# A change to a kernel

A Trainium2 kernel in raw Bass for eight cores. Each change is traced through the code before it is run; then its result is given, and at the end why.

## The inputs

From the reference program:

~~~python
D_MODEL = 1024
BATCH = 4
SEQ = 4096
DEPTH = 1
CHUNK = 64
LEFT_CHUNKS = 8
BAND = (LEFT_CHUNKS + 1) * CHUNK
D_MIX = D_MODEL
D_ATTN = D_MIX // 2
HEAD_DIM = 64
N_HEADS = D_ATTN // HEAD_DIM
D_CONV = D_MIX - D_ATTN
CONV_GROUPS = 8
CONV_WIDTH = 31
MAX_REL = 128
D_FF = 2816
D_IN = 3 * D_ATTN + 2 * D_CONV
EPS = 1e-6
NEG_INF = -1e30
kernel_name = "hymba_conformer_chunk_attn_conv_block"
def setup_inputs(seed: int = 0) -> dict:
    key = jax.random.key(seed)
    ks = jax.random.split(key, 20)
    L = DEPTH
    f32 = jnp.float32
    def normal(k, shape, scale):
        return jax.random.normal(k, shape, f32) * scale
    def gain(k, shape):
        return 1.0 + 0.02 * jax.random.normal(k, shape, f32)
    return {
        "x": jax.random.normal(ks[0], (BATCH, SEQ, D_MODEL), f32),
        "ffn1_norm": gain(ks[1], (L, D_MODEL)),
        "ffn1_gate": normal(ks[2], (L, D_MODEL, D_FF), D_MODEL ** -0.5),
        "ffn1_up": normal(ks[3], (L, D_MODEL, D_FF), D_MODEL ** -0.5),
        "ffn1_down": normal(ks[4], (L, D_FF, D_MODEL), D_FF ** -0.5),
        "mix_norm": gain(ks[5], (L, D_MODEL)),
        "w_in": normal(ks[6], (L, D_MODEL, D_IN), D_MODEL ** -0.5),
        "rel_bias": normal(ks[7], (L, 2 * MAX_REL + 1, N_HEADS), 0.1),
        "dw_kernel": normal(ks[8], (L, CONV_WIDTH, D_CONV), CONV_WIDTH ** -0.5),
        "dw_bias": normal(ks[9], (L, D_CONV), 0.02),
        "conv_ln_g": gain(ks[10], (L, D_CONV)),
        "conv_ln_b": normal(ks[11], (L, D_CONV), 0.02),
        "w_out": normal(ks[12], (L, D_MIX, D_MODEL), D_MIX ** -0.5),
        "ffn2_norm": gain(ks[13], (L, D_MODEL)),
        "ffn2_gate": normal(ks[14], (L, D_MODEL, D_FF), D_MODEL ** -0.5),
        "ffn2_up": normal(ks[15], (L, D_MODEL, D_FF), D_MODEL ** -0.5),
        "ffn2_down": normal(ks[16], (L, D_FF, D_MODEL), D_FF ** -0.5),
        "final_norm": gain(ks[17], (D_MODEL,)),
    }
~~~

## The kernel

This version passes the check below. Parts that the changes do not touch are left out, as marked.

~~~python
import numpy as np
from collections import namedtuple
from contextlib import ExitStack
import concourse.bass as bass
import concourse.mybir as mybir
from concourse.bass_utils import run_bass_kernel_spmd
F32 = mybir.dt.float32
BF16 = mybir.dt.bfloat16
AF = mybir.ActivationFunctionType
ALU = mybir.AluOpType
D = 1024
DFF = 2816
EPS = 1e-6
HALF = [(0, 12), (12, 10)]
CS_GAIN = 0
CS_DWB = 32
CS_LNG = 64
CS_LNB = 96
CS_RB = 128
CS_N = 136
CC_U = 5
CC_S = 0
CC_I = 80 * CC_U
CC_O = CC_I + 128
CC_N = CC_O + 128
C2_N = 80 * (16 - CC_U)
FB = [[[(1, 2, 0), (1, 2, 0)], [(3, 4), (3, 4)]], [[(0, 1, 2), (1, 2)], [(3, 4), (3, 4)]]]
COLS = [[(384, 512), (0, 512), (0, 512), (0, 512), (0, 512)], [(0, 512), (0, 512), (0, 512), (0, 512), (0, 384)]]
OWN = [(1, 2), (3, 4)]
XS = [0, 1, 2, 0, 1]
HS = [0, 1, 2, 0, 2]
KS = [0, 1, 2, 0, 1]
CSTEPS = [(144, 128), (128, 112)]
CFRONT = [(16, 0), (0, 0)]
HIST = 4
TABLES = 4
RAW = [(1, 2), (0, 1, 2)]
CONVS = [[3,3],[2,3]]
AFFINE = [[(3,),(3,)],[(3,),(3,)]]
ENDS = [((0, 256), (256, 512)), ((0, 256), (256, 384))]
STEPS = [
    ([(-1, 0, 512, 0)], (0, 128, 256), (448,)),
    ([(0, 0, 512, 0)], (0, 256, 128), ()),
    ([(-4, 0, 128, 0), (-2, 0, 384, 128)], None, (64, 448)),
    ([(-3, 0, 256, 0), (2, 256, 512, 256)], (256, 512, 128), (192,)),
    ([(3, 384, 512, 0), (1, 128, 512, 128)], (0, 384, 0), ()),
]
STEPS_FRONT = [
    ([(-1, 0, 512, 0)], (0, 128, 256), (448,)),
    ([(0, 0, 512, 0)], (0, 256, 128), ()),
    ([(1, 128, 512, 128)], (128, 384, 128), ()),
    ([(2, 256, 512, 256)], (256, 512, 128), ()),
    ([(3, 384, 512, 0)], (0, 128, 128), ()),
]
STEPS_SHORT = [
    ([(-1, 0, 384, 0)], (0, 128, 256), ()),
    ([(0, 0, 384, 0)], (0, 256, 128), ()),
    ([(-4, 0, 128, 0), (-2, 0, 384, 128)], None, (64, 448)),
    ([(-3, 0, 256, 0), (2, 256, 384, 256)], (256, 384, 128), (192,)),
    ([(1, 128, 384, 128)], (128, 384, 128), ()),
]
def steps_of(part, b):
    if part == 0 and b == 1:
        return STEPS_FRONT
    if part == 1 and b == 4:
        return STEPS_SHORT
    return STEPS
def step_columns(pieces):
    return min(c for _, _, _, c in pieces), max(c + q1 - q0 for _, q0, q1, c in pieces)
def width(part, b):
    return COLS[part][b][1] - COLS[part][b][0]
def blk(b):
    return (b - 1) % 2
ADDED = {(0, 0, 3): 7, (0, 0, 4): 4, (0, 2, 2): 4, (0, 2, 4): 4, (0, 1, 1): 6, (0, 1, 3): 6, (0, 3, 1): 6, (0, 3, 3): 6,
         (1, 0, 2): 4, (1, 0, 3): 7, (1, 0, 4): 4, (1, 2, 2): 4, (1, 2, 4): 4, (1, 1, 1): 6, (1, 1, 3): 6, (1, 3, 1): 6,
         (1, 3, 3): 6}
LAG = 2
EARLY = [[4,4],[4,6]]
AHEAD = [[7, 7], [4, 4]]
SHARE = [[[3, 2, 2, 2], [3, 2, 2, 2]], [[3, 3, 3, 3], [2, 2, 1, 1]]]
SPOTS = [4, 4, 1, 3, 0, 2]
def attention_plan(front, bs, ahead, fill):
    out = []
    steps = [(0, 0, 0)] * front + [(b, j, s) for b in bs for j in range(4) for s in range(5)]
    last = [s == (4 if b > 0 else 0) for b, j, s in steps]
    nq = 0
    def scores(upto):
        nonlocal nq
        while nq < min(upto, len(steps)):
            out.append(("qk",) + steps[nq])
            nq += 1
    scores(2)
    out += ahead
    late = None
    for e in range(len(steps) + LAG + 5):
        k = e - LAG
        if e < len(steps):
            out.append(("ex",) + steps[e])
            out.append(("em",) + steps[e])
        if late is not None and e == late[2] + 2:
            out.append(("nl",) + late[:2])
        if late is not None and e == late[2] + 3:
            out += [("nx",) + late[:2], ("at",) + late[:2]]
            late = None
        if 0 <= k < len(steps) and last[k]:
            out.append(("pv",) + steps[k])
            late = steps[k][:2] + (e,)
            out.append(("oc",) + late[:2])
            scores(e + 3)
            out += fill[k]
        elif 0 <= k < len(steps):
            scores(e + 3)
            out.append(("pv",) + steps[k])
            out += fill[k]
        else:
            scores(e + 3)
    return out
def added(part, w, b):
    return ADDED.get((part, w, b), 0)
def make_plan(part):
    P = []
    fa, fb, fc = FB[part][0][0]
    def gu(f, b, pc, f2):
        if part == 0 and b == 0 and f2 == 1:
            return
        P.append(("gu", f, b, pc, f2))
        taken(f, b, pc, f2)
    def taken(f, b, pc, f2):
        if f == 0 and b in RAW[part]:
            P.extend([("gx", f, b, pc, f2), ("gs", f, b, pc, f2), ("gy", f, b, pc, f2), ("gm", f, b, pc, f2)])
        else:
            P.extend([("gs", f, b, pc, f2), ("gm", f, b, pc, f2)])
    def sq(w, b, *kcs):
        for k in kcs:
            P.append(("sq", w, b, k))
            if 0 < k < added(part, w, b):
                P.append(("sa", w, b, k))
    def st(w, b, *kcs):
        P.extend(("st", w, b, k) for k in kcs if k >= added(part, w, b) - 1)
    def rs(w, b):
        P.append(("rs", w, b))
    def ap(w, b, *kcs):
        P.extend(("ap", w, b, k) for k in kcs)
    def ffn(sb, f):
        bs = FB[part][sb][f]
        if sb == 0 and f == 0:
# ... lines 147 to 195 left out
            for pc in range(3 if part == 1 else 0):
                for f2 in range(2):
                    gu(0, fc, pc, f2)
            first = 3
        elif f == 0:
            u = 0
# ... lines 202 to 220 left out
            for pc in range(3):
                for f2 in range(2):
# ... lines 223 to 225 left out
                    u += 1
            first = 3
        else:
            nb = bs[1]
# ... lines 230 to 239 left out
            gu(1, bs[0], 1, 1)
            front = len(bs) == 3
            for pc in range(2):
                for f2 in range(2):
                    if front and pc == 0:
                        sq(2, 0, *range(4 * f2, 4 * f2 + 4))
                    gu(1, nb, pc, f2)
                    if front and pc == 0:
                        st(2, 0, *range(4 * f2, 4 * f2 + 4))
                    if front and pc == 0 and f2 == 1:
                        rs(2, 0)
                    if front and pc == 1 and f2 == 0:
                        ap(2, 0, *range(8))
            for pc in range(2 if front else 0):
                for f2 in range(2):
                    gu(1, 0, pc, f2)
            first = 2
        for hf, (f0, nf) in enumerate(HALF):
            for pc in range(f0 // 2, (f0 + nf) // 2):
                if pc < first:
                    continue
                for b in bs:
# ... lines 262 to 269 left out
            else:
                last_down(sb, f, [(b,) for b in bs] if len(bs) == 2 else [(1,), (2,), (0,)] if part == 1 else [(1, 0), (2,)])
    def dn(f, b, hf, dg, dm2):
        if part == 0 and b == 0 and dm2 == 0:
            return
        P.append(("dn", f, b, hf, dg, dm2))
        P.append(("rr", f, b, hf, dg, dm2))
# ... lines 277 to 295 left out
    def last_down(sb, f, groups):
# ... lines 297 to 302 left out
        for gi, group in enumerate(groups):
# ... lines 304 to 308 left out
            for i in range(6):
# ... lines 310 to 316 left out
                if i == 0:
                    for a in done:
                        st(nw, a, 6, 7)
                        rs(nw, a)
                behind = len(done) == 2 or (done == (1,) and nw == 3)
                if not behind or i > 0:
                    for b in group:
# ... lines 324 to 326 left out
                if 1 <= i <= 4:
                    n = len(aps) // 4
                    for a, k in aps[n * i - n:n * i]:
                        ap(nw, a, k)
# ... lines 331 to 337 left out
        def stats(n):
            nonlocal k
            for t, i in norm[k:k + n]:
                P.append(("th", t, i))
                if (t, i) == (0, 7):
                    P.append(("rt", 0))
            k += n
# ... lines 345 to 374 left out
    def uc(b, c):
        P.extend([("uc", b, c), ("us", b, c), ("um", b, c)])
    def mix(sb):
        b0, b1 = OWN[sb]
        late = 0 if sb == 0 and part == 1 else b1
        sq(1, late, 6, 7)
        P.append(("uc", b0, 0))
        st(1, late, 6, 7)
        rs(1, late)
        ap(1, late, 0, 1, 2)
        P.extend([("uv", b0, 0), ("us", b0, 0), ("um", b0, 0)])
        ap(1, late, 3, 4, 5)
        uc(b0, 1)
        ap(1, late, 6, 7)
        if sb == 1:
            P.append(("hc",))
        if sb == 1 or part == 0:
            uc(b0, 2)
        tb = [("tb", sb, n) for n in range(TABLES)]
        if sb == 0 and part == 0:
# ... lines 395 to 400 left out
            uc(0, 2)
            P.append(tb[1])
            uc(b0, 3)
            uc(b1, 3)
            P.append(tb[2])
        elif sb == 0:
            uc(b1, 0)
            uc(b1, 1)
            uc(0, 0)
            P.append(("mv", sb, 0))
            uc(b0, 2)
            P.append(tb[0])
            uc(b1, 2)
            uc(0, 2)
            P.append(tb[1])
            uc(b0, 3)
            uc(b1, 3)
            P.append(tb[2])
        else:
            uc(b1, 0)
            uc(b1, 1)
            P.append(("mv", sb, 0))
            P.append(tb[0])
            uc(b1, 2)
            P.append(tb[1])
            uc(b0, 3)
            P.append(tb[2])
            uc(b1, 3)
        P.append(("mv", sb, 1))
        P.extend(tb[3:])
        if sb == 0:
            P.append(("hs",))
        front = 1 if part == 0 and sb == 0 else 0
        later = [(b1, which, j) for which in (1, 0) for j in range(4)]
        later += [(b1, 2, j) for j in range(width(part, b1) // 128)]
        early = later[:EARLY[part][sb]]
        later = later[len(early):]
        keys = [(b0, 1, j) for j in range(4)] + early[:4]
        rest = [(b0, 0, j) for j in range(4)] + [(b0, 2, j) for j in range(4)] + early[4:]
        if front:
            pj = [(0, 1, j) for j in range(4)] + keys
            pj += [x for j in range(4) for x in (rest[j], (0, 0, j))] + [(0, 2, 3)] + rest[4:]
        elif sb == 0:
            pj = [(0, 1, j) for j in range(4)] + keys + rest[:4] + [(0, 2, j) for j in range(4)] + rest[4:]
        else:
            pj = keys + rest
        n = 0
        ln = 0
        done = 0
        for k, g in enumerate(pj):
            P.extend([("pj",) + g + (4 + k % 4, 0), ("pj",) + g + (4 + k % 4, 1)])
            small = front and g[0] == 0
            P.append(("pe",) + g + (1 if n < 16 or small or k >= len(pj) - 3 else (k + 1) % 2,))
            if n == 16 and not small:
                if ln == 0:
                    P.extend([("cx", sb, 14), ("cx", sb, 15), ("lm", sb), ("lr", sb)])
                    norm = norm_pieces(sb)
                    groups = sum(not (front and x[0] == 0) for x in pj[k + 1:])
                else:
                    upto = min(len(norm), -(-len(norm) * ln // groups))
                    P.extend(x for piece in norm[done:upto] for x in piece)
                    done = max(done, upto)
                ln += 1
            for _ in range(0 if k < (3 if front else 1) else 1 if small else CONVS[part][sb]):
                if n < 16:
                    conv(sb, n)
                    n += 1
        P.extend(x for piece in norm[done:] for x in piece)
        P.append(("co", sb))
        fill = [[] for _ in range(42)]
        ahead = []
        places = [-1] * AHEAD[part][sb]
        for pair, n in enumerate(SHARE[part][sb]):
            places += sorted(front + 5 * pair + SPOTS[i] for i in range(n))
        for k, g in enumerate(later):
            for piece in range(2):
                e = places[2 * k + piece]
                at = ahead if e < 0 else fill[e]
                at.append(("pj",) + g + (6 + k % 2, piece))
            at.append(("pe",) + g + (1,))
        for d in range(8):
            fill[front + 22 + 2 * d].append(("wo", b0, d, (4, 5, 6, 7), 6 + d % 2))
            fill[front + 23 + 2 * d] += [("wo", b0, d, (0, 1, 2, 3), 6 + d % 2), ("wr", b0, d, 6 + d % 2)]
        fill[front + 39] += [("sq", 2, b0, k) for k in range(4)]
        P.extend(attention_plan(front, (b0, b1), ahead, fill))
        for d in range(3):
            P.append(("wo", b1, d, (4, 5, 6, 7, 0, 1, 2), d))
            if d == 1:
                st(2, b0, 0, 1, 2, 3)
                sq(2, b0, 4, 5, 6, 7)
        for d in range(3):
            P.extend([("wo", b1, d, (3,), d), ("wr", b1, d, d)])
        st(2, b0, 4, 5, 6, 7)
        rs(2, b0)
        k = 0
        for d in range(3, 8):
            P.append(("wo", b1, d, (4, 5, 6, 7, 0, 1, 2, 3), d % 4))
            n = (1, 2, 1, 2, 1)[d - 3]
            ap(2, b0, *range(k, k + n))
            k += n
            P.append(("wr", b1, d, d % 4))
            if front:
                for d2 in ((0,), (1, 2), (3,), (4, 5), (6, 7))[d - 3]:
                    P.extend([("wo", 0, d2, (4, 5, 6, 7, 0, 1, 2, 3), 4 + d2 % 2), ("wr", 0, d2, 4 + d2 % 2)])
        ap(2, b0, 7)
    def norm_pieces(sb):
        out = []
        for i in range(4):
            out += [[("ls", sb, i)], [("lx", sb, i)]]
            if i > 0:
                out[-2].append(("lc", sb, i - 1))
            if i in AFFINE[part][sb]:
                out.append([("lg", sb, i)])
            elif CFRONT[part][sb]:
                out[-1].append(("lg", sb, i))
        return out + [[("lc", sb, 3)]]
    def conv(sb, n):
        P.extend([("cv", sb, n), ("ce", sb, n), ("cb", sb, n)])
        if n + TABLES < 16:
            P.append(("tb", sb, n + TABLES))
        P.append(("cd", sb, n))
        if n >= 2:
            P.append(("cx", sb, n - 2))
# ... lines 524 to 543 left out
PLANS = [make_plan(part) for part in range(2)]
def sb_of(b):
    return 0 if b < 3 else 1
Programs = namedtuple("Programs", "pe act dve pool sp")
def build_nc():
    nc = bass.Bass("TRN2", target_bir_lowering=False)
    def din(name, shape):
        return nc.dram_tensor(name, list(shape), F32, kind="ExternalInput").ap()
# ... lines 552 to 561 left out
    gmv_d = [[nc.dram_tensor("gmv%d%d" % (sb, i), [128 * 2368], BF16).ap() for i in range(2)] for sb in range(2)]
    cmv_d = [nc.dram_tensor("cmv%d" % sb, [128, 8, 512], BF16).ap() for sb in range(2)]
    cmvM_d = nc.dram_tensor("cmvM", [128, 8, 64], BF16).ap()
    xm_d = nc.dram_tensor("xm", [128, 8, 128], F32).ap()
    part_d = nc.dram_tensor("part", [1, 1], mybir.dt.int32, kind="ExternalInput").ap()
    yout_d = nc.dram_tensor("yout", [5, 128, 4096], F32, kind="ExternalOutput").ap()
    with ExitStack() as es:
        def sb_t(name, shape, dt):
            return es.enter_context(nc.sbuf_tensor(name, list(shape), dt))
        def sem(name):
            return es.enter_context(nc.semaphore(name))
# ... lines 573 to 576 left out
        V = sb_t("V", [128, 3, 4, 4, 192], BF16)
# ... lines 578 to 581 left out
        E = sb_t("E", [128, 8, 384], BF16)
# ... lines 583 to 590 left out
        sp2 = [es.enter_context(nc.psum_tensor("psS%d" % i, [128, 2, 512], F32)) for i in range(2)]
        pso = [es.enter_context(nc.psum_tensor("psO%d" % i, [128, 512], F32)) for i in range(4)]
        ps = [sp2[0][:, 0, :], sp2[0][:, 1, :], sp2[1][:, 0, :], sp2[1][:, 1, :]] + [t[:, :] for t in pso]
        def carve(off, nbytes, dt):
            a = scr[:, off // 4:(off + nbytes) // 4]
            return a if dt is F32 else a.bitcast(dt)
        AT = carve(0, 36864, BF16).rearrange("p (b f t) -> p b f t", b=3, f=12)
# ... lines 598 to 606 left out
        PN = 6
# ... lines 608 to 660 left out
        a_pj = sem("a_pj")
# ... lines 662 to 695 left out
        def program(part):
            PLAN = PLANS[part]
            N = {}
            count = {}
            for it in PLAN:
# ... lines 701 to 707 left out
                key = it
                if kind == "pj":
                    if it[5] == 1:
                        N[it[:4]] = count.get("pj", 0)
                        count["pj"] = count.get("pj", 0) + 1
                    continue
                if kind in ("pe", "wr"):
# ... lines 715 to 724 left out
            SQUARES = [it for it in PLAN if it[0] in ("sq", "sh")]
            def norm_n(w, b):
                return N["rs", w, b]
            def rstd_of(i):
                return sums[:, 0, :] if i == 2 else rstd[:, i % 2, :]
            UNIT = {N[it]: it for it in PLAN if it[0] in ("gu", "uc")}
            def gate_bank_free(h, u):
                if u >= 2 and ("gx",) + UNIT[u - 2][1:] in N:
                    h.wait_ge(v_gx, N[("gx",) + UNIT[u - 2][1:]] + 1)
                elif u >= 2:
                    h.wait_ge(v_pr, u - 1)
            def up_bank_free(h, u):
                if u >= 2 and ("gy",) + UNIT[u - 2][1:] in N:
                    h.wait_ge(v_gy, N[("gy",) + UNIT[u - 2][1:]] + 1)
                elif u >= 2:
                    h.wait_ge(v_pr, u - 1)
            def gate_of(u):
                return second[:, u - 2, :] if u in (2, 3) else tmp[:, u % 2, :]
            def up_done(u):
                return 2 * u + 2 if u > 1 else u + 3
            def gate_done(u):
                return 2 * u + 1 if u > 1 else u + 1
            first_of = FB[part][0][0][0]
            front_of = FB[part][0][0][1]
            def wd(b):
                return width(part, b)
            def by_chunk(flat, n):
                return flat[:, 0:32 * n].rearrange("p (h c t) -> p h c t", h=8, c=4)
            def by_half(flat, n):
                return flat[:, 0:32 * n].rearrange("p (i h c t) -> p i h c t", i=2, h=8, c=2)
# ... lines 755 to 759 left out
            def unit_sums(sb, n0, n1):
                n = 2 * csteps[sb]
                if n0 < cunits[sb]:
                    flat = acc[sb][:, n0 * n:n1 * n]
                else:
                    flat = accM[:, (n0 - cunits[sb]) * n:(n1 - cunits[sb]) * n]
                return flat.rearrange("p (r t) -> p r t", t=csteps[sb])
            def sums_of(sb, i):
                n0, n1, k = 4 * i, 4 * i + 4, cunits[sb]
                return [unit_sums(sb, a, b) for a, b in ((n0, min(n1, k)), (max(n0, k), n1)) if a < b]
            def kept(sb, n):
                m = 4 * csteps[sb]
                i = n % ckept[sb]
                return cbl[:, i * m:(i + 1) * m].rearrange("p (i r t) -> p i r t", i=2, r=2)
            def hidden(f, b, kc):
                if part == 0 and b == 0 and f == 1:
                    return hM[:, kc // 2, kc % 2, :]
                return hb[:, HS[b], kc, COLS[part][b][0]:COLS[part][b][1]]
            def resid(f, b, kc):
                if part == 0 and b == 0 and f == 1:
                    return xM[:, kc, :]
                return xres[:, XS[b], kc, COLS[part][b][0]:COLS[part][b][1]]
            def tiles(b):
                return range(COLS[part][b][0] // 128, COLS[part][b][1] // 128)
            def squares_free(h, q):
                key = SQUARES[q]
                if key[0] == "sq" and key[3] < added(part, key[1], key[2]) - 1:
                    h.wait_ge(v_sa, N["sa", key[1], key[2], max(key[3], 1)] + 1)
                else:
                    h.wait_ge(st_mm, N[("st" if key[0] == "sq" else "th",) + key[1:]] + 1)
            def end_chunk(i):
                return (i + 2) % 8
            for i in range(6):
                N["dn", 1, 4, 1, 1 + i // 2, i % 2] = N["dh", i, 1]
            def query(b, j):
                return qM[:, j, :] if b == 0 else qT[:, blk(b), j, 0:wd(b)]
            def evac(h, key):
                key = ("pe",) + key
                h.wait_ge(a_pj if N[key + ("by",)] == "pea" else v_pj, N[key] + 1)
            GU_LOADS = []
            D_LOADS = []
            GU_FREE = []
            D_FREE = []
            for sb in range(2):
                b0, b1 = OWN[sb]
                for f in range(2):
                    GU_LOADS += [wgu_d[f][i] for i in range(11)]
# ... lines 807 to 810 left out
                    if f == 0:
                        GU_LOADS += [win_d[i] for i in range(5)] + [wout_d[i] for i in range(2)]
                        GU_FREE += [(pr_mm, 2 * (N["uc", b1, c] + 1)) for c in (1, 3)]
                        GU_FREE += [(pj_mm, N["pj", b1, which, tiles(b1)[-1] if which == 2 else 3] + 1)
                                    for which in (1, 0, 2)]
                        GU_FREE += [(wo_mm, N["wo", 0 if part == 0 and sb == 0 else b1, d] + 1) for d in (3, 7)]
            GU_SB = 29
            def gu_at(sb, f, pc):
                return GU_SB * sb + 18 * f + pc
            def gu_wait(h, p):
                h.wait_ge(s_gu[p % 3], 16 * (p // 3 + (p % 3 > 0)))
            def d_wait(h, p):
                h.wait_ge(s_d[p % 3], 16 * (p // 3 + 1))
            def d_buf(p):
                if p % 3 == 2:
                    return gP[:, 0:3072]
                return dr[:, (p % 3) * 3072:(p % 3 + 1) * 3072]
            def values(slot, tt):
                return V[:, slot, tt, :, :].rearrange("p j (x d) -> p j x d", x=3)[:, :, 0:3:2, :]
            def key_tile(b, m):
                return (KS[b - 1], m + 4) if m < 0 else (KS[b], m)
            def pe(h):
                seen = set()
                def first(*key):
                    new = key not in seen
                    seen.add(key)
                    return new
                h.wait_ge(v_set, 1)
                for it in PLAN:
# ... lines 840 to 843 left out
                    elif kind == "st":
                        w, b, kc = it[1:]
                        i = norm_n(w, b)
                        bank = 6 + i % 2
                        n = added(part, w, b)
                        if kc == max(n - 1, 0):
# ... lines 850 to 855 left out
                        else:
                            h.wait_ge(a_sq, N["sq", w, b, kc] + 1)
                        h.matmul(ps[bank][:, 0:wd(b)], lhsT=onesS[:, :], rhs=sq[:, N["sq", w, b, kc] % 4, 0:wd(b)],
                                 start=(kc == max(n - 1, 0)),
                                 stop=(kc == 7)).then_inc(st_mm, 1)
                    elif kind in ("gu", "gv"):
                        f, b, pc, f2 = it[1:]
                        sb = sb_of(b)
                        u = N["gu", f, b, pc, f2]
                        p = gu_at(sb, f, pc)
                        wv = gur[:, p % 3, :].rearrange("p (u k c) -> p u k c", u=2, k=8)
                        if p > 1 and first("gl", p):
                            gu_wait(h, p)
                        if f == 1 and b == OWN[sb][0] and pc == 0:
                            h.wait_ge(v_wr, N["wr", OWN[sb][1], 5 + 2 * f2] + 1)
                        new = first("gu", f, b)
                        i = norm_n(0 if f == 0 else 2, b)
                        if p == 0 and b == first_of:
# ... lines 874 to 900 left out
                        for half in (1,) if kind == "gv" else (0,) if ("gv",) + it[1:] in N else (0, 1):
                            if half == 0:
                                gate_bank_free(h, u)
                            else:
                                up_bank_free(h, u)
                            if p == 1 and first("gl", p, half):
                                if half == 0:
                                    h.wait_ge(s_g1, 16)
# ... lines 909 to 916 left out
                    elif kind == "dn":
                        f, b, hf, dg, dm2 = it[1:]
                        sb = sb_of(b)
                        f0, nf = HALF[hf]
                        w = N[it]
                        p = sb * 16 + f * 8 + hf * 4 + dg
                        wv = d_buf(p)[:, 0:nf * 256].rearrange("p (f c) -> p f c", f=nf)
                        if first("dl", p):
                            d_wait(h, p)
                        if first("dn", f, b, hf):
                            h.wait_ge(v_pr, N["gu", f, b, (f0 + nf) // 2 - 1, 1] + 1)
                        if f == 1 and hf == 0 and dg == 0 and dm2 == 0:
# ... lines 929 to 931 left out
                        if w >= 2:
                            h.wait_ge(v_rr, w - 1)
                        a = FB[part][sb][f].index(b)
                        if part == 0 and b == 0:
                            for dm in range(2):
# ... lines 937 to 946 left out
                    elif kind == "dh":
# ... lines 948 to 952 left out
                        wv = d_buf(p)[:, 0:nf * 256].rearrange("p (f c) -> p f c", f=nf)
                        if first("dl", p):
                            d_wait(h, p)
                        h.wait_ge(v_rr, w - 1)
# ... lines 957 to 969 left out
                    elif kind in ("uc", "uv"):
                        b, c = it[1:]
                        sb = sb_of(b)
                        u = N["uc", b, c]
                        p = gu_at(sb, 0, 11 + c // 2)
                        wv = gur[:, p % 3, :].rearrange("p (k c) -> p k c", k=8)
                        if first("gl", p):
                            gu_wait(h, p)
                        h.wait_ge(v_pr, u - 1)
                        new = first("uc", b)
                        c0 = 448 if part == 1 and b == 0 else COLS[part][b][0]
                        c1 = COLS[part][b][1]
# ... lines 982 to 994 left out
                        for ab in (1,) if kind == "uv" else (0,) if ("uv",) + it[1:] in N else (0, 1):
# ... lines 996 to 1001 left out
                            mm.then_inc(pr_mm, 1)
                    elif kind == "pj":
                        b, which, j, bank, piece = it[1:]
                        sb = sb_of(b)
                        p = gu_at(sb, 0, (14, 13, 15)[which])
                        wv = gur[:, p % 3, :].rearrange("p (k c) -> p k c", k=8)
                        if first("gl", p):
                            gu_wait(h, p)
                        if first("pj", b):
                            h.wait_ge(v_ap, 8 * (norm_n(1, b) + 1))
                        n = N[it[:4]]
                        if piece == 1:
                            pass
                        elif first("pjb", sb, bank):
                            if bank < 6:
                                h.wait_ge(v_rr, DN_BEFORE[sb])
                            else:
                                h.wait_ge(a_ln, norm_n(1, 4 if sb == 1 else 2 if part == 0 else 0) + 1)
                        else:
                            evac(h, PJ_USED[n])
                        for kc in range(4 * piece, 4 * piece + 4):
                            if which < 2:
                                mm = h.matmul(ps[bank][:, 0:wd(b)], lhsT=wv[:, kc, j * 128:(j + 1) * 128],
                                              rhs=hidden(0, b, kc), start=(kc == 0), stop=(kc == 7))
                            else:
                                mm = h.matmul(ps[bank], lhsT=hb[:, HS[b], kc, j * 128:(j + 1) * 128],
                                              rhs=wv[:, kc, :], start=(kc == 0), stop=(kc == 7))
                        if piece == 1:
                            mm.then_inc(pj_mm, 1)
                    elif kind == "qk":
                        b, j, s = it[1:]
                        sb = sb_of(b)
                        e = N[it]
                        if s == 0:
                            for jj in (j,) if b > 0 else range(4):
                                evac(h, (b, 0, jj))
                                evac(h, (b, 1, jj))
                        if j == 0 and s == 0 and b != OWN[sb][1]:
                            h.wait_ge(v_lm, 4 * (sb + 1))
                        if e >= 2:
                            h.wait_ge(a_ex, e - 1)
                        for hd in range(2):
                            po = hd * 64
                            if b == 0:
                                for jj in range(4):
                                    mm = h.matmul(sp2[e % 2][:, hd, jj * 128:(jj + 1) * 128],
                                                  lhsT=kT[po:po + 64, 0, jj, 384:512], rhs=qM[po:po + 64, jj, :],
                                                  start=True, stop=True, skip_group_check=True)
                                continue
                            for m, q0, q1, c0 in steps_of(part, b)[s][0]:
                                slot, tt = key_tile(b, m)
                                mm = h.matmul(sp2[e % 2][:, hd, c0:c0 + q1 - q0],
                                              lhsT=kT[po:po + 64, slot, j, tt * 128:(tt + 1) * 128],
                                              rhs=qT[po:po + 64, blk(b), j, q0:q1], start=True, stop=True,
                                              skip_group_check=True)
                        mm.then_inc(qk_mm, 1)
                    elif kind == "pv":
                        b, j, s = it[1:]
                        h.wait_ge(v_em, N["em", b, j, s] + 1)
                        a = N["oc", b, j]
                        if j == 0:
                            for tt in tiles(b) if b == 0 else [m for m, _, _, _ in steps_of(part, b)[s][0] if m >= 0]:
                                evac(h, (b, 2, tt))
                        pb = Pt[N["ex", b, j, s] % PN]
                        for hd in range(2):
                            if s == 0 and a >= 1:
                                h.wait_ge(v_oc, 2 * a - 1 + hd)
                            if b == 0:
                                for jj in range(4):
                                    mm = h.matmul(ps[4 + hd][:, jj * 128:(jj + 1) * 128],
                                                  lhsT=V[:, 0, 3, jj, hd * 64:hd * 64 + 128],
                                                  rhs=pb[:, hd, jj * 128:(jj + 1) * 128], start=True, stop=True,
                                                  skip_group_check=True)
                                continue
                            for m, q0, q1, c0 in steps_of(part, b)[s][0]:
                                slot, tt = key_tile(b, m)
                                mm = h.matmul(ps[4 + hd][:, q0:q1], lhsT=V[:, slot, tt, j, hd * 64:hd * 64 + 128],
                                              rhs=pb[:, hd, c0:c0 + q1 - q0], start=(s == 0), stop=(s == 4), skip_group_check=True)
                        mm.then_inc(pv_mm, 1)
                    elif kind == "cv":
                        sb, n = it[1:]
                        k = N[it]
                        c, q = n // 4, n % 4
                        steps = csteps[sb]
                        h.wait_ge(v_tb, k + 1)
                        if n in (0, 8):
                            h.wait_ge(s_gp[n // 8], 16 * (sb + 1))
                        if n == 0:
                            h.wait_ge(v_pr, N["um", OWN[sb][1], 3] + 1)
                        if n >= 2:
                            h.wait_ge(a_ce, k - 1)
                        for r in range(2):
                            for d in range(5):
                                mm = h.matmul(ps[n % 2][:, r * steps:(r + 1) * steps], lhsT=tbl[:, n % TABLES, 5 * r + d, :],
                                              rhs=by_half(gP, HIST + steps)[:, c // 2, 2 * q + r, c % 2, HIST - d:HIST + steps - d],
                                              start=(d == 0), stop=(d == 4), skip_group_check=True)
                        mm.then_inc(cv_mm, 1)
                    elif kind == "cx":
                        sb, n = it[1:]
                        k = N[it]
                        h.wait_ge(a_cb, k + 1)
                        h.wait_ge(v_cd, k + 1)
                        for r in range(2):
                            mm = h.matmul(ps[2][:, 0:2 * csteps[sb]], lhsT=onesC, rhs=kept(sb, n)[:, :, r, :],
                                          start=(n == 0 and r == 0), stop=(n == 15 and r == 1))
                        mm.then_inc(cx_mm, 1)
                    elif kind == "wo":
                        b, d, kcs, bank = it[1:]
                        sb = sb_of(b)
                        p = gu_at(sb, 0, 16 + d // 4)
                        wv = gur[:, p % 3, :].rearrange("p (k c) -> p k c", k=8)
                        if first("gl", p):
                            gu_wait(h, p)
                        if first("wo", b):
                            if b == 0:
                                h.wait_ge(s_cm, 16)
                            else:
                                h.wait_ge(s_co, 16 * (sb + 1))
                            if b == OWN[sb][0]:
                                for tt in tiles(OWN[sb][1])[-2:]:
                                    evac(h, (OWN[sb][1], 2, tt))
                        if kcs[0] == 4:
                            if b == 0:
                                if d < 2:
                                    h.wait_ge(v_oc, 2 * (N["oc", 2, 3] + 1))
                                else:
                                    h.wait_ge(v_wr, N["wr", 0, d - 2] + 1)
                            elif blk(b) == 0 and d >= 2:
                                h.wait_ge(v_wr, N["wr", b, d - 2] + 1)
                            elif blk(b) == 1 and d < 4:
                                h.wait_ge(a_ex, N["ex", b, 3, 4] + 1)
                            elif blk(b) == 1:
                                h.wait_ge(v_wr, N["wr", b, d - 4] + 1)
                        for kc in kcs:
                            if kc < 4 and first("coA", b, kc):
                                h.wait_ge(v_at, 2 * (N["at", b, 0 if b == 0 else kc] + 1))
                            if kc < 4:
                                rhs = coAM[:, kc, :, :] if b == 0 else coA[:, blk(b), kc, 0:wd(b)]
                            elif b == 0:
                                rhs = coM[:, :, kc - 4, :].rearrange("p h (k t) -> p k h t", k=2)
                            else:
                                rhs = by_chunk(coC[sb], cmain[sb])[:, :, kc - 4, blk(b) * 64:blk(b) * 64 + wd(b) // 8].rearrange(
                                    "p h (k t) -> p k h t", k=wd(b) // 64)
                            mm = h.matmul(ps[bank][:, 0:wd(b)], lhsT=wv[:, kc, (d % 4) * 128:(d % 4 + 1) * 128], rhs=rhs,
                                          start=(kc == 4), stop=(kc == 3))
                        if kcs[-1] == 3:
                            mm.then_inc(wo_mm, 1)
            TH0 = [0, 6]
            TH1 = [7, 5]
            PJ_USED = {}
            used = {}
            for it in PLAN:
                if it[0] == "pj" and it[5] == 0:
                    PJ_USED[N[it[:4]]] = used.get(it[4])
                    used[it[4]] = it[1:4]
            DN_BEFORE = [N["rr", 0, 2 if part == 0 else 0, 1, 3, 1] + 1, N["rr", 0, 4, 1, 3, 1] + 1]
            def act(h):
                h.wait_ge(v_set, 1)
                tl = 0
                for it in PLAN:
                    kind = it[0]
                    if kind == "tl":
                        if tl:
                            h.wait_ge(a_tl, tl)
                        tl += 1
                        h.activation(out=tiny[:, 1:2], in_=tiny[:, 0:1], func=AF.Ln).then_inc(a_tl, 1)
                    elif kind == "ts":
                        h.wait_ge(a_tl, tl)
                        tl += 1
                        h.activation(out=tiny[:, 1:2], in_=tiny[:, 0:1], func=AF.Silu).then_inc(a_tl, 1)
                    elif kind == "sq":
                        w, b, kc = it[1:]
                        q = N[it]
                        if w == 0:
                            h.wait_ge(s_x[XS[b]][kc // 2], 16 * (sb_of(b) + 1))
                        elif w == 2:
                            h.wait_ge(v_wr, N["wr", b, kc] + 1)
                        else:
                            h.wait_ge(v_rr, N["rr", w // 2, b, 1, kc // 2, 1 if part == 0 and b == 0 else kc % 2] + 1)
                        if q >= 4:
                            squares_free(h, q - 4)
                        h.activation(out=sq[:, q % 4, 0:wd(b)], in_=resid(w // 2, b, kc), func=AF.Square).then_inc(a_sq, 1)
                    elif kind == "sh":
                        t, k = it[1:]
                        q = N[it]
                        if k < 6:
                            h.wait_ge(v_rr, N["rh", k, t] + 1)
                        else:
                            h.wait_ge(v_rr, N["rr", 1, 4, 1, 0, k - 6] + 1)
                        squares_free(h, q - 4)
                        t0, t1 = ENDS[part][t]
                        h.activation(out=sq[:, q % 4, 0:t1 - t0], in_=xres[:, XS[4], end_chunk(k), t0:t1],
                                     func=AF.Square).then_inc(a_sq, 1)
                    elif kind == "rt":
                        t = it[1]
                        i = N[it]
                        t0, t1 = ENDS[part][t]
                        rt = rstd[:, N["rt", 0] % 2, t0:t1]
                        h.wait_ge(st_mm, N["th", t, TH1[t]] + 1)
                        h.wait_ge(v_ap, 8 * (N["rt", 0] - 1))
                        h.activation(out=rt, in_=ps[6 + i % 2][:, 0:t1 - t0], func=AF.Ln, bias=EPS).then_inc(a_ln, 1)
                        h.wait_ge(a_ln, i + 1)
# ... lines 1204 to 1239 left out
                    elif kind == "pe":
                        b, which, j, k = it[1:]
                        if k % 2:
                            continue
                        bank = PJ_BANK[b, which, j]
                        h.wait_ge(pj_mm, N["pj", b, which, j] + 1)
                        if part == 0 and b == 3 and which == 2:
                            for p in range(2):
                                h.wait_ge(s_om[p], 16)
                        if which == 0:
                            h.mul(out=query(b, j), in_=ps[bank][:, 0:wd(b)], mul=0.125).then_inc(a_pj, 1)
                        elif which == 1:
                            h.copy(out=kT[:, KS[b], j, COLS[part][b][0]:COLS[part][b][1]],
                                   in_=ps[bank][:, 0:wd(b)]).then_inc(a_pj, 1)
                        else:
                            h.copy(out=values(KS[b], j),
                                   in_=ps[bank].rearrange("p (j h d) -> p j h d", j=4, h=2)).then_inc(a_pj, 1)
                    elif kind == "ex":
                        b, j, s = it[1:]
                        e = N[it]
# ... lines 1260 to 1333 left out
            PJ_BANK = {it[1:4]: it[4] for it in PLAN if it[0] == "pj"}
            def dve(h):
# ... lines 1336 to 1341 left out
                for it in PLAN:
# ... lines 1343 to 1382 left out
                    elif kind == "gm":
# ... lines 1384 to 1386 left out
                        if f == 0 and b in RAW[part]:
                            h.wait_ge(v_gy, N[("gy",) + it[1:]] + 1)
                            h.wait_ge(a_pr, u + 1)
                            h.tensor_tensor(out=AT[:, FB[part][0][f].index(b), ft, :], in0=raw_up[:, u % 2, :],
                                            in1=gate_of(u), op=ALU.mult).then_inc(v_pr, 1)
                            continue
                        h.wait_ge(pr_mm, 2 * u + 2)
                        h.wait_ge(a_pr, u + 1)
                        if part == 0 and b == 0:
                            h.tensor_tensor(out=AT[:, FB[part][0][f].index(0), ft:ft + 2, 0:128],
                                            in0=ps[2 * (u % 2) + 1][:, 0:256].rearrange("p (f t) -> p f t", f=2),
                                            in1=tmp[:, u % 2, 0:256].rearrange("p (f t) -> p f t", f=2),
                                            op=ALU.mult).then_inc(v_pr, 1)
                            continue
                        h.tensor_tensor(out=AT[:, FB[part][sb_of(b)][f].index(b), ft, 0:wd(b)], in0=ps[2 * (u % 2) + 1][:, 0:wd(b)],
                                        in1=tmp[:, u % 2, 0:wd(b)], op=ALU.mult).then_inc(v_pr, 1)
                    elif kind == "sa":
# ... lines 1404 to 1445 left out
                    elif kind == "um":
# ... lines 1447 to 1457 left out
                        else:
                            gv = by_half(g, HIST + csteps[sb_of(b)])[:, c // 2]
                            t0 = HIST if b == 0 else HIST + cfront[sb_of(b)] + blk(b) * 64
                            nk = wd(b) // 64
                            if part == 0 and b == 0:
# ... lines 1463 to 1514 left out
                    elif kind == "pe":
                        b, which, j, k = it[1:]
                        if k % 2 == 0:
                            continue
                        bank = PJ_BANK[b, which, j]
                        h.wait_ge(pj_mm, N["pj", b, which, j] + 1)
                        if which == 0:
                            h.tensor_scalar(out=query(b, j), in0=ps[bank][:, 0:wd(b)], scalar1=0.125, scalar2=None,
                                            op0=ALU.mult).then_inc(v_pj, 1)
                        elif which == 1:
                            h.tensor_copy(out=kT[:, KS[b], j, COLS[part][b][0]:COLS[part][b][1]],
                                          in_=ps[bank][:, 0:wd(b)]).then_inc(v_pj, 1)
                        else:
                            h.tensor_copy(out=values(KS[b], j),
                                          in_=ps[bank].rearrange("p (j h d) -> p j h d", j=4, h=2)).then_inc(v_pj, 1)
                    elif kind == "em":
                        b, j, s = it[1:]
                        e = N[it]
# ... lines 1533 to 1547 left out
                    elif kind == "oc":
                        b, j = it[1:]
                        a = N[it]
                        n = 512 if b == 0 else wd(b)
                        h.wait_ge(pv_mm, N["pv", b, j, 0 if b == 0 else 4] + 1)
                        if a >= 1:
                            h.wait_ge(v_at, 2 * a)
# ... lines 1555 to 1626 left out
                    elif kind == "wr":
                        b, d, bank = it[1:]
                        xo = resid(1, b, d)
                        if b == 0 and d == 0:
                            h.wait_ge(s_xm, 16)
                        h.wait_ge(wo_mm, N["wo", b, d] + 1)
                        h.tensor_tensor(out=xo, in0=ps[bank][:, 0:wd(b)], in1=xo, op=ALU.add).then_inc(v_wr, 1)
            def pool(h):
                gi, di = 1, 0
# ... lines 1636 to 1648 left out
                def d_load(p):
                    src, cols = D_LOADS[p]
                    if p >= 3:
                        h.wait_ge(*D_FREE[p - 3])
                    if p in (8, 24):
                        h.wait_ge(cv_mm, 16 * (p // 16 + 1))
                    h.dma_start(out=d_buf(p)[:, 0:cols], in_=src).then_inc(s_d[p % 3], 16)
                def gu_loads(n):
                    nonlocal gi
                    for _ in range(n):
                        if gi < 2 * GU_SB:
                            gu_load(gi)
                            gi += 1
                def d_loads(n):
                    nonlocal di
                    for _ in range(n):
                        if di < len(D_LOADS):
                            d_load(di)
                            di += 1
# ... lines 1668 to 1687 left out
                def load(b, *parts):
                    c0, c1 = COLS[part][b]
                    for p in parts:
                        h.dma_start(out=xres[:, XS[b], 2 * p:2 * p + 2, c0:c1],
                                    in_=xin_d[b, :, 1024 * p:1024 * (p + 1)].rearrange("p (k t) -> p k t", k=2)[:, :, c0:c1]
                                    ).then_inc(s_x[XS[b]][p], 16)
# ... lines 1694 to 1785 left out
            def _(h):
                with h.If(h.value_load(part_d[0:1, 0:1]) == 0):
                    programs[0].pe(h)
                with h.Else():
                    programs[1].pe(h)
            @block.scalar
            def _(h):
                with h.If(h.value_load(part_d[0:1, 0:1]) == 0):
                    programs[0].act(h)
                with h.Else():
                    programs[1].act(h)
            @block.vector
            def _(h):
                with h.If(h.value_load(part_d[0:1, 0:1]) == 0):
                    programs[0].dve(h)
                with h.Else():
                    programs[1].dve(h)
            @block.gpsimd
            def _(h):
                with h.If(h.value_load(part_d[0:1, 0:1]) == 0):
                    programs[0].pool(h)
                with h.Else():
                    programs[1].pool(h)
            @block.sync
            def _(h):
                with h.If(h.value_load(part_d[0:1, 0:1]) == 0):
                    programs[0].sp(h)
                with h.Else():
                    programs[1].sp(h)
    return nc
def _prep_shared(inp):
# ... lines 1817 to 1860 left out
    S = np.zeros((16, 8, 32, 40), f)
# ... lines 1862 to 1866 left out
    S = S.reshape(128, 1280)
    cc[:, CC_S:CC_S + 80 * CC_U] = S[:, 0:80 * CC_U]
    cc[:, CC_I:CC_I + 128] = np.repeat(np.repeat(np.eye(16, dtype=f), 8, axis=0), 8, axis=1)
    cc[:, CC_O:CC_O + 128] = np.tile(np.eye(8, dtype=f), (16, 16)) / 512
# ... lines 1871 to 1885 left out
def _place(n):
    t = np.arange(n)
    tok = np.empty(n, np.int64)
    tok[(t // 64) * 64 + (t % 8) * 8 + (t % 64) // 8] = t
    return tok
# ... lines 1891 to 1911 left out
_NC_CACHE = {}
# ... lines 1913 to 1932 left out
~~~

## The check

Each version is built for the chip and then run in the instruction-level simulator with its race detector on. The run must end, and the outputs must be finite and agree with the reference within bounds. A version can fail by a data race, a semaphore race, a deadlock, NaN or inf, wrong values, a read of memory that it has not written, or a refusal by the build. The simulator fills memory that was never written with NaN and refuses most reads of bytes that still belong to an earlier tile. The race detector takes semaphore waits and drains, with what follows from them, as order. Queue order serves between TensorE's matmuls and transposes, except in the row-tile case below; on another engine it does not order a compute instruction's write after an earlier compute instruction's read, whatever the distance. It also counts as data races, when nothing orders them, two engines on one PSUM bank and 32-partition quadrant, reads included; two matmuls from different row tiles of one tiling mode into one bank and quadrant; and two Pool instructions in which different Q7 cores both read or both write the same 16 partitions, the cores being counted from each operand's start partition. A wait on an engine's compute instruction covers its earlier compute instructions. Most reads of SBUF or PSUM bytes last written under another tensor's name are refused, padding included.

## Change 1, to the kernel above

~~~diff
--- before.py
+++ after.py
@@ -75,6 +75,7 @@
          (1, 0, 2): 4, (1, 0, 3): 7, (1, 0, 4): 4, (1, 2, 2): 4, (1, 2, 4): 4, (1, 1, 1): 6, (1, 1, 3): 6, (1, 3, 1): 6,
          (1, 3, 3): 6}
 LAG = 2
+PRE = 2
 EARLY = [[4,4],[4,6]]
 AHEAD = [[7, 7], [4, 4]]
 SHARE = [[[3, 2, 2, 2], [3, 2, 2, 2]], [[3, 3, 3, 3], [2, 2, 1, 1]]]
@@ -89,12 +90,13 @@
         while nq < min(upto, len(steps)):
             out.append(("qk",) + steps[nq])
             nq += 1
-    scores(2)
+    nq = PRE
+    scores(PRE + 2)
     out += ahead
     late = None
     for e in range(len(steps) + LAG + 5):
         k = e - LAG
-        if e < len(steps):
+        if PRE <= e < len(steps):
             out.append(("ex",) + steps[e])
             out.append(("em",) + steps[e])
         if late is not None and e == late[2] + 2:
@@ -444,6 +446,8 @@
             pj = [(0, 1, j) for j in range(4)] + keys + rest[:4] + [(0, 2, j) for j in range(4)] + rest[4:]
         else:
             pj = keys + rest
+        sooner = ([(0, 0, 0)] * front + [(b0, 0, s) for s in range(PRE)])[:PRE]
+        state = 0
         n = 0
         ln = 0
         done = 0
@@ -461,6 +465,12 @@
                     P.extend(x for piece in norm[done:upto] for x in piece)
                     done = max(done, upto)
                 ln += 1
+            if ln >= 3 and k > pj.index((0, 0, 3) if front else (b0, 0, 0)):
+                if state == 0:
+                    P.extend((kind,) + x for x in sooner for kind in ("qk", "ex"))
+                if state == 1:
+                    P.extend(("em",) + x for x in sooner)
+                state += 1
             for _ in range(0 if k < (3 if front else 1) else 1 if small else CONVS[part][sb]):
                 if n < 16:
                     conv(sb, n)
~~~

### Trace

1. The diff, hunk by hunk.
 - `PRE = 2` is a new constant.
 - `attention_plan`: `nq = PRE; scores(PRE + 2)` skips emission of `qk` 0 and 1 and emits 2 and 3 first. `if PRE <= e < len(steps)` drops `ex` and `em` 0 and 1.
 - `mix`: `sooner` names the two skipped steps and `state` starts at 0.
 - `pj` loop: at `ln >= 3` and after a given index, `qk` and `ex` of both steps are appended, and `em` of both one trip later. Touched: `sp2[0]`, `sp2[1]` (banks 0 to 3), `Pt`, `qk_mm`, `a_ex`, `v_em`.

2. Are the skipped steps the same as the added ones? `steps = [(0, 0, 0)] * front + [(b, j, s) ...]` begins, for front, with (0,0,0), (1,0,0). `sooner` gives the same after `[:PRE]`. Without front both give (b0,0,0), (b0,0,1). The numbers in `N` follow plan order, and the order within each kind is unchanged: part 0 sb 0 has e = 0..40 and sb 1 begins at 41. Bank parity and `Pt[... % PN]` are therefore as before.

3. Does every `mix` reach both states? Run by hand with `CONVS`.
 - Part 0 sb 0: 25 entries; `n` is 1 after k=3, 4 after k=4, 13 after k=7, 16 after k=8. `ln` is 1, 2, 3 at k=9, 10, 11. The index of (0,0,3) is 19, so `qk`/`ex` come at k=20 and `em` at k=21.
 - Part 0 sb 1: 16 entries, `n` = 16 after k=6, `ln` = 3 at k=9, index 8: `qk`/`ex` at k=9, `em` at k=10.
 - Part 1 sb 0: 24 entries, two convolutions a trip, 16 after k=8; index 12: k=13 and 14.
 - Part 1 sb 1: 18 entries, 16 after k=6; index 8: k=9 and 10.
 Each step is emitted exactly once, since `state` passes 0 and 1 once.

4. Are Q and K written before the early `qk`? `if s == 0` waits on `evac(h, (b, 0, jj))` and `evac(h, (b, 1, jj))`. For b=0 that is all four `jj`; (0,0,3) is k=19, before 20. In the front list (1,0,0) is k=12 and (1,1,0) is k=4. Elsewhere (b0,0,0) sits at the index, its `pe` emitted one trip before. None of these waits points at a later plan item.

5. Step (1,0,0) also reads `key_tile(1, -1)`, slot 0 tile 3, from block 0. That is (0,1,0), evacuated at k=0 with parameter 1, so on VectorE. (1,1,0) at k=4 is also evacuated there (`n < 16`), and its `v_pj` wait covers the earlier one. For block 3 the tile is `KS[2]` = 2, written in the previous half. The early `pj` of block 4 writes slot 1, so no overlap. Step (b0,0,1) uses m=0, its own key tile 0, under the same evacuations.

6. Are banks 0 to 3 free when the early `qk` writes them? The conv uses `ps[n % 2]`, banks 0 and 1, and `cx` writes bank 2. Before `cx` 15 TensorE waits `a_cb` and `v_cd` for unit 15, covering the conv bank readers up to there on both engines. Bank 2 is then read by the layer-norm statistics; `qk` with j=0, s=0 waits `h.wait_ge(v_lm, 4 * (sb + 1))`, and this wait travels with the first of the two steps. The remaining `pj` items name banks `4 + k % 4`, so 4 to 7. Bank 3 served the `uc` units, and `cv` n=0 waits `v_pr` for the last `um`. The Trainium skill's PSUM page demands a guard per bank and quadrant; these waits are such guards if `v_lm` closes the last reader of bank 2.

7. Can that wait deadlock? `("lm", sb)` is emitted at `ln == 0`, at least two counted trips before the new `qk`. If `v_lm` rises by four inside `lm`, the wait is met. If it rose once in each of four `lc` pieces, the last would follow `em` in VectorE order, and `em` needs `ex`, which needs `qk`: a cycle. The incrementing lines are left out. The file's naming (`v_oc` for `oc`, `v_em` for `em`, `v_wr` for `wr`, `v_cd` for `cd`) points at `lm`, but that is not proof.

8. The engines' orders around the insert: `qk` follows `pj` k; `ex` follows the `pe` and norm items of trip k; `em` follows those of trip k+1. VectorE reaches `em` after evacuating k+1, so TensorE's next `pj` is not held by `em`. ScalarE at `ex` waits on `qk`, which needs only earlier evacuations, `lm` and, in sb 1, `ex` of the previous half. The norm items between belong to earlier plan places. No printed wait closes a cycle.

9. The later consumers. `scores(4)` emits `qk` 2 and 3, waiting `a_ex >= e - 1`; for e=2 and 3 these are 1 and 2, both from `ex` already emitted. In sb 1 of part 0, e=43 waits 42, met after `ex` 41. In the loop, e=2 emits `ex` 2 and `em` 2, then k=0 emits `pv` 0, which waits `v_em` 1. For front, `last[0]` is true and `oc` follows as before. At the end e runs to `len(steps) + LAG + 4`, unchanged. `pv` writes banks 4 and 5 only in the attention phase, at its old place. `ahead` now follows four `qk` instead of two, with banks 6 and 7 still waited by `evac(h, PJ_USED[n])`.

10. `Pt` is the new early write: `ex` and `em` now touch two of the `PN = 6` buffers while the norm pieces still read the conv sums. Where `Pt` lies is left out, as are the bodies of `ex` and `em`. Tables read by `cv` and blocks read by `cx` would be finished, since `qk` follows them on TensorE and `ex` presumably waits for `qk`. A share with `acc`, `accM` or the norm temporaries would conflict; no printed line shows such a share. `E` is a tensor of its own by `sb_t("E", ...)`.

11. Weighing: plan counts, operands, key tiles, PSUM banks and printed waits agree in all four mixes, and no certain fault appears. The riskiest access is the early `qk` into banks 2 and 3, closed by `h.wait_ge(v_lm, 4 * (sb + 1))` on the reading of `lm` above. The remaining doubt is storage shared by `Pt` with unfinished norm data, which would be a race, and a hidden wait, which would be a hang. The forecast is that the check is passed.

Verdict before the run: it passes the check (chance of passing: 66 in 100).

### Result

The version failed with a data race.

~~~text
PsumBankConflict: PSUM bank conflict (core 0): PE WRITE(psO1) and the earlier Activation READ(psO1) both use PSUM bank 5, partitions 0-31, and nothing orders them: the earlier instruction is Activation instruction #202 and engine PE is only synchronized with Activation instructions through #201.
Prior Instruction I-17691 : ACT TensorCopy out=[dt.bfloat16@V_set+3072:[[9216, 128], [192, 4], [128, 2], [1, 64]]] in=[dt.float32@psO1_set:[[512, 128], [1, 512]]]  update:S[a_pj]++1
Current Instruction I-2731 :  PE Matmult out=[dt.float32@psO1_set:[[512, 128], [1, 128]]] in=[dt.bfloat16@scr_set+12928:[[18560, 128], [1, 128]], dt.bfloat16@V_set+2368:[[9216, 128], [1, 128]]] start_tensor_calc=True stop_tensor_calc=True tile_size=(128, 128) tile_position=(0, 0) 
~~~

## Trying a fix

TensorE's `pv` (0,0,0) writes bank 5 (psO1), and nothing orders it after the read by ScalarE instruction 202. In the front list (1,2,0) is k=21, bank `4 + k % 4` = 5, evacuated by ScalarE into V+3072. Formerly `ex` 0 followed every `pe`, so `v_em` covered this reader. The line appending `sooner` at k=20 puts `ex` before that `pe`, and `em` follows only k=21 on VectorE. `pv` has no bank wait at a=0; at a>=1 its `v_oc` concerns only earlier attention. Part 1's second half slips likewise: k=16 and 17 are evacuated after `em` at k=10, and `ahead` waits only for k=14 and 15. Each half's first `pv` needs the last projection evacuation of both banks. Waiting there keeps the early scores; delaying `ex` would undo them.

~~~diff
--- before.py
+++ after.py
@@ -1075,4 +1075,6 @@
                         pb = Pt[N["ex", b, j, s] % PN]
                         for hd in range(2):
+                            if j == 0 and s == 0 and b != OWN[sb_of(b)][1]:
+                                evac(h, LAST_PJ[sb_of(b), 4 + hd])
                             if s == 0 and a >= 1:
                                 h.wait_ge(v_oc, 2 * a - 1 + hd)
@@ -1160,4 +1162,5 @@
             TH1 = [7, 5]
             PJ_USED = {}
+            LAST_PJ = {}
             used = {}
             for it in PLAN:
@@ -1165,4 +1168,5 @@
                     PJ_USED[N[it[:4]]] = used.get(it[4])
                     used[it[4]] = it[1:4]
+                    LAST_PJ[sb_of(it[1]), it[4]] = it[1:4]
             DN_BEFORE = [N["rr", 0, 2 if part == 0 else 0, 1, 3, 1] + 1, N["rr", 0, 4, 1, 3, 1] + 1]
             def act(h):
~~~

The waits name the last `pj` of banks 4 and 5 in each half and let `evac` choose `a_pj` or `v_pj`, so both readers are ordered before the first `pv`. Those evacuations stand earlier in the plan and need only their projections, so no cycle arises. No buffer or count is added. The main risk is a hidden second race: the left-out `ex` and norm bodies may share storage with `Pt`, especially in the second half, which the run had not reached. Chance of passing: 77 in 100.

The patched version passed the check.

The run confirms that waiting for the last projection evacuation of banks 4 and 5 removes the reported conflict and that no second fault appears; it was not run on a chip. The patch cures the fault and keeps the early scores. In the front half (1,0,0) repeats the waits of (0,0,0), which adds no order. No run tested part 1's second half without the new waits, so that exposure rests on the recount. It also rests on left-out lines: there `qk` 4 waits for `ex` 2 before the first `pv`, and `ex` 2 follows norm items whose engines and waits are not printed and might cover a VectorE evacuation. In the text before the patch, "every `pe`" holds only for the `pj` list and `ahead`, since the `pe` items of `fill` came after `ex` 0. VectorE evacuates nothing at k=21: its last evacuation before `em` is k=20's.

## Why change 1 failed

The deciding rule comes from the check and the Trainium skill's PSUM page: engines sharing a bank and quadrant must be ordered, reads included. On overlap a chip raises `PSUM_COLLISION`, and values can be corrupted. Before the change, the `a_ex >= 1` of `qk` 2 already covered every ScalarE evacuation of the `pj` list. In the failing version bank 4 of this half happened to stay covered: the third `ahead` projection waits for later[0]'s `pe`, behind k=24's on VectorE.

The trace in hindsight. Step 9 went wrong: "`pv` writes banks 4 and 5 only in the attention phase, at its old place." An unchanged place was taken for unchanged protection. Step 6 listed the projections' "banks `4 + k % 4`, so 4 to 7" but checked only 0 to 3. Step 8 placed `ex` after the `pe` of trip k and `em` after that of trip k+1, so ahead of the later `pe` items, yet used this only to look for a cycle. Its "VectorE reaches `em` after evacuating k+1" is false in the failing half, where k+1 is 21 and ScalarE evacuates it. Step 11 is false for the same reason where it says that "PSUM banks and printed waits agree in all four mixes".

Computing the bank and engine of each `pj` item after the insert, k=21 among them, and asking what orders its evacuation before the first `pv`, would have shown it. The storage of `Pt` and the hidden waits, which steps 10 and 11 named as the remaining doubt, gave no fault: the patched version passed with both unchanged. Steps 2, 3 and 5 recount correctly.

To carry over. When a change moves an instruction earlier on an engine, list every later consumer that waits on its semaphore, directly or through another engine, and check which earlier instructions of that engine the wait used to cover, PSUM bank readers included.
